# A change to a kernel

A Trainium2 kernel in Tile for eight cores. Each change is traced through the code before it is run; then its result is given, and at the end why.

## The inputs

From the reference program:

~~~python
D_MODEL = 1024
BATCH = 1
SEQ = 512
DEPTH = 2
RMS_EPS = 1e-6
NEG_INF = -1e30
Q_BLOCK = 128
GLA_HEADS = 4
GLA_DK = 64
GLA_DV = 128
GLA_GATE_RANK = 16
GLA_TAU = 16.0
GLA_CHUNK = 64
DSA_HEADS = 4
DSA_HEAD_DIM = 64
IDX_HEADS = 8
IDX_DIM = 32
DSA_TOPK = 256
MLA_HEADS = 4
MLA_Q_RANK = 192
MLA_KV_RANK = 128
MLA_NOPE_DIM = 64
MLA_ROPE_DIM = 32
MLA_V_DIM = 64
MLA_QK_DIM = MLA_NOPE_DIM + MLA_ROPE_DIM
ROPE_THETA = 10000.0
D_FF = 4 * D_MODEL
GLA_WIDTH = GLA_HEADS * GLA_DV
DSA_WIDTH = DSA_HEADS * DSA_HEAD_DIM
MLA_WIDTH = MLA_HEADS * MLA_V_DIM
D_MIX = GLA_WIDTH + DSA_WIDTH + MLA_WIDTH
IN_SPLITS = (
    GLA_HEADS * GLA_DK,
    GLA_HEADS * GLA_DK,
    GLA_WIDTH,
    GLA_WIDTH,
    GLA_GATE_RANK,
    DSA_WIDTH,
    DSA_WIDTH,
    DSA_WIDTH,
    IDX_HEADS * IDX_DIM,
    IDX_DIM,
    IDX_HEADS,
    MLA_Q_RANK,
    MLA_KV_RANK,
    MLA_ROPE_DIM,
)
D_IN = sum(IN_SPLITS)
kernel_name = "hybrid_gla_dsa_mla_parallel_heads"
~~~

The reference program's inputs, by name, type and shape, before any split over the cores:

~~~text
x: bfloat16 [1, 512, 1024]
attn_norm: bfloat16 [2, 1024]
w_in: bfloat16 [2, 1024, 2968]
gla_gate_up: bfloat16 [2, 16, 256]
gla_gate_bias: bfloat16 [2, 256]
gla_out_norm: bfloat16 [2, 4, 128]
dsa_q_norm: bfloat16 [2, 64]
dsa_k_norm: bfloat16 [2, 64]
dsa_out_norm: bfloat16 [2, 4, 64]
mla_q_latent_norm: bfloat16 [2, 192]
mla_kv_latent_norm: bfloat16 [2, 128]
mla_w_uq: bfloat16 [2, 192, 384]
mla_w_ukv: bfloat16 [2, 128, 512]
mla_q_norm: bfloat16 [2, 96]
mla_k_norm: bfloat16 [2, 96]
mla_out_norm: bfloat16 [2, 4, 64]
w_out: bfloat16 [2, 1024, 1024]
mlp_norm: bfloat16 [2, 1024]
w_up: bfloat16 [2, 1024, 4096]
w_down: bfloat16 [2, 4096, 1024]
~~~

## The kernel

This version passes the check below. Parts that the changes do not touch are left out, as marked.

~~~python
import numpy as np
import concourse.bass as bass
from concourse import mybir
ACT = mybir.ActivationFunctionType
ALU = mybir.AluOpType
AX = mybir.AxisListType
F32 = mybir.dt.float32
BF16 = mybir.dt.bfloat16
GROUPS = [list(range(8))]
NEG = -1e30
RING = 7
EPS = 1e-6
def input_shard_spec():
    return {"x": (None, ("core_a", "core_b", "hbm"), None)}
def _const_table():
    c = np.zeros((128, 712), np.float32)
    c[:, 0:128] = np.eye(128)
    i = np.arange(128)
    same = (i[:, None] // 64) == (i[None, :] // 64)
    a, b = i[:, None] % 64, i[None, :] % 64
    c[:, 128:256] = a == b
    c[:, 256:384] = (same & (a <= b)) / 16.0
# ... lines 23 to 48 left out
def kernel(tc, ins, outs):
    nc = tc.nc
    out = outs[0]
    V, S, P, T = nc.vector, nc.scalar, nc.gpsimd, nc.tensor
    ctab = nc.inline_tensor(_const_table(), name="ctab")
    rtab = nc.inline_tensor(_rank_table(), name="rtab")
    A_, B_ = slice(0, 64), slice(64, 128)
# ... lines 56 to 60 left out
    ):
        S.preload_act_table_set("natural_log_exp_and_others")
        def ps(name):
            return pp.tile([128, 512], F32, name=name, tag="ps")
        SHARED = {"sgm", "xg", "rl", "a32", "Lm", "Ld", "rr", "qw0", "qw1", "sqm", "sqd", "EE"}
        ALIAS = {"tmx": "az", "qdh": "pTs", "qmh": "pTs", "XA": "R2", "HA": "R1", "Z": "R1", "aT0": "R2", "aT0_": "pTs", "aT1_": "pTs", "src": "R3", "src0": "R2", "src1": "R3", "OT_hi": "hT_hi", "OT_lo": "hT_lo", "xo0": "iqs", "wt": "ke", "tsw": "la", "xo1": "qkg", "stt": "iqs", "mr": "acc", "st": "qkg", "gx": "qkd", "junk2": "junk"}
        def sb(shape, name, dt=F32, bufs=1):
            if name in SHARED:
                return sp.tile(shape, dt, name=name, tag="t2k", bufs=5)
            return sp.tile(shape, dt, name=name, tag=ALIAS.get(name, name), bufs=bufs)
        pid = nc.sync.partition_id()
        Xb = sb([128, 512], "Xb", BF16)
        xv = ins["x"][0].rearrange("q (h c) -> h q c", h=2)
        nc.sync.dma_start(out=Xb[A_, :], in_=xv[0])
        nc.sync.dma_start(out=Xb[B_, :], in_=xv[1])
        CT = cp.tile([128, 584], F32, name="CT")
        nc.scalar.dma_start(out=CT[:, 0:256], in_=ctab[:, 0:256])
        ident = CT[:, 0:128]
# ... lines 79 to 87 left out
        RT = cp.tile([128, 904], F32, name="RT")
        cm_idx = RT[:, 0:256]
        cmask = RT[:, 256:768]
# ... lines 91 to 94 left out
        identb = cp.tile([128, 128], BF16, name="identb")
        glT = cp.tile([17, 64], F32, name="glT")
        P.memset(glT[:], 1.0)
        def row(name, l, a=None, b=None):
            ap = ins[name][l:l + 1, :] if len(ins[name].shape) == 2 else ins[name][l:l + 1].rearrange("o a b -> o (a b)")
            return ap if a is None else ap[:, a:b]
        def load_small(l, e1, e2, e3):
            g = {}
            small = wp.tile([128, 1920], BF16, name=f"gains{l}", tag="gains")
            def ld(eng, off, rows, n, src):
                dst = small[rows, off:off + n]
                eng.dma_start(out=dst if src.shape[0] == 1 and len(src.shape) == 2 else dst.rearrange("p (a b) -> p a b", a=src.shape[1]),
                              in_=src.partition_broadcast(64) if len(src.shape) == 2 else src.broadcast_to([64] + list(src.shape[1:])))
                return small[:, off:off + n]
            ld(e1, 0, A_, 512, row("attn_norm", l, 0, 512))
            g["attn"] = ld(e1, 0, B_, 512, row("attn_norm", l, 512, 1024))
            ld(e2, 512, A_, 192, row("mla_q_latent_norm", l))
            ld(e2, 512, B_, 128, row("mla_kv_latent_norm", l))
            g["latfull"] = small[:, 512:704]
            ld(e3, 800, A_, 64, row("dsa_q_norm", l))
            g["dsaqk"] = ld(e3, 800, B_, 64, row("dsa_k_norm", l))
            uq0 = wp.tile([128, 384], BF16, name=f"uq0{l}", tag="uq0")
            e3.dma_start(out=uq0[:], in_=ins["mla_w_uq"][l, 0:128, :])
            uq1 = wp.tile([64, 384], BF16, name=f"uq1{l}", tag="uq1")
            e3.dma_start(out=uq1[:], in_=ins["mla_w_uq"][l, 128:192, :])
            ukv = wp.tile([128, 512], BF16, name=f"ukv{l}", tag="ukv")
            e3.dma_start(out=ukv[:], in_=ins["mla_w_ukv"][l])
            ld(e3, 704, A_, 96, row("mla_q_norm", l))
            g["mlaqk"] = ld(e3, 704, B_, 96, row("mla_k_norm", l))
            gu = wp.tile([17, 256], BF16, name=f"gu{l}", tag="gu")
            e3.dma_start(out=gu[0:16, :], in_=ins["gla_gate_up"][l])
            e3.dma_start(out=gu[16:17, :], in_=row("gla_gate_bias", l))
            g["glao"], g["dsao"], g["mlao"], g["mlp"] = small[:, 864:1120], small[:, 1120:1248], small[:, 1248:1376], small[:, 1376:1888]
            def late(e4):
                for e, rows in enumerate((A_, B_)):
                    ld(e4, 864, rows, 256, eo("gla_out_norm", e))
                    ld(e4, 1120, rows, 128, eo("dsa_out_norm", e))
                    ld(e4, 1248, rows, 128, eo("mla_out_norm", e))
                ld(e4, 1376, A_, 512, row("mlp_norm", l, 0, 512))
                ld(e4, 1376, B_, 512, row("mlp_norm", l, 512, 1024))
            def eo(name, e):
                return ins[name][l:l + 1, e::2, :]
            g["late"] = late
            guf = wp.tile([17, 256], F32, name=f"guf{l}", tag="guf")
            GC = wp.tile([128, 96], F32, name=f"GC{l}", tag="GC")
            GS = wp.tile([128, 32], F32, name=f"GS{l}", tag="GS")
            g.update(gu=gu, guf=guf, uq0=uq0, uq1=uq1, ukv=ukv, GC=GC, GS=GS)
            return g
        def prep_small(g):
            P.tensor_copy(g["guf"][:], g["gu"][:])
            mk = g["mlaqk"]
            P.tensor_copy(g["GC"][:, 0:64], mk[:, 0:64])
            P.tensor_tensor(g["GC"][:, 64:96], mk[:, 64:96], ropeC, ALU.mult)
            P.tensor_tensor(g["GS"][:, 0:16], mk[:, 80:96], ropeS[:, 0:16], ALU.mult)
            P.tensor_tensor(g["GS"][:, 16:32], mk[:, 64:80], ropeS[:, 16:32], ALU.mult)
        W = [None, None]
        WIN = (((2320, 2968), (1536, 1808)), ((1808, 2320), (0, 512)), ((512, 1536),))
        def load_in(l, which, gate=None):
            v = ins["w_in"][l].rearrange("(k p) c -> p k c", p=128)
            for i in which:
                t = wp.tile([128, 8, 1024], BF16, name=f"win{l}_{i}", tag="ring", bufs=RING)
                if gate is not None:
                    P.tensor_copy(t[0:1, :, ::512], gate)
                o = 0
                for a, b in WIN[i]:
                    n = 4 if b - a < 300 else 16 if b - a > 1000 else 8
                    for j in range(n):
                        ks = slice(j * 8 // n, j * 8 // n + max(8 // n, 1))
                        if n == 16:
                            c0 = a + j % 2 * 512
                            nc.sync.dma_start(out=t[:, ks, o + c0 - a:o + c0 - a + 512], in_=v[:, ks, c0:c0 + 512])
                            continue
                        nc.sync.dma_start(out=t[:, ks, o:o + b - a], in_=v[:, ks, a:b])
                    W[l].setdefault("win", []).append((t, a, b, o))
                    o += b - a
                    if l == 0 and a == 2320:
                        nc.sync.dma_start(out=RT[:, 0:256], in_=rtab[bass.ds(pid * 128, 128), 0:256])
                if l == 0 and i == 1:
                    nc.sync.dma_start(out=RT[:, 256:904], in_=rtab[bass.ds(pid * 128, 128), 256:904])
        def load_out(l, part=None, gate=None):
            if part in (None, 0):
                W[l]["wout"] = wp.tile([128, 8, 1024], BF16, name=f"wout{l}", tag="ring", bufs=RING)
            t = W[l]["wout"]
            wo = ins["w_out"][l]
            if gate is not None:
                for p0 in (0, 64):
                    P.tensor_copy(t[p0:p0 + 1, 0 if part is None else 4:8, 0:2], gate[p0:p0 + 1, 0:16 if part is None else 8].rearrange("p (a b) -> p a b", b=2))
            if part in (None, 0):
                for k in range(4):
                    nc.sync.dma_start(out=t[:, k, :], in_=wo[128 * k:128 * k + 128])
            if part in (None, 1):
                for j in range(2):
                    for pr in range(2):
                        r0 = 512 + j * 256 + pr * 128
                        nc.sync.dma_start(out=t[pr * 64:pr * 64 + 64, 4 + 2 * j:6 + 2 * j, :], in_=wo[r0:r0 + 128].rearrange("(e d) c -> d e c", e=2))
        def load_mlp_ts(l, gate):
            for key, src in (("up", ins["w_up"][l].rearrange("(k p) (b c) -> b p k c", p=128, b=4)),
                             ("dn", ins["w_down"][l].rearrange("(b k p) c -> b p k c", p=128, b=4))):
                W[l][key] = []
                for c in range(4):
                    t = wp.tile([128, 8, 1024], BF16, name=f"{key}{l}{c}", tag="ring", bufs=RING)
# ... lines 196 to 206 left out
        def load_mlp_tp(l, gate):
            t = wp.tile([128, 8192], BF16, name=f"mlp{l}", tag="ring", bufs=RING)
            P.tensor_copy(t[0:1, ::512], gate)
            up = t[:, 0:4096].rearrange("p (k c) -> p k c", k=8)
            dn = t[:, 4096:8192].rearrange("p (k c) -> p k c", k=4)
            us = ins["w_up"][l][:, bass.ds(pid * 512, 512)].rearrange("(k p) c -> p k c", p=128)
            ds = ins["w_down"][l][bass.ds(pid * 512, 512), :].rearrange("(k p) c -> p k c", p=128)
            for j in range(4):
                nc.sync.dma_start(out=up[:, 2 * j:2 * j + 2, :], in_=us[:, 2 * j:2 * j + 2, :])
            for j in range(4):
                nc.sync.dma_start(out=dn[:, j, :], in_=ds[:, j, :])
            W[l]["up"], W[l]["dn"] = up, dn
        W[0] = load_small(0, nc.scalar, nc.gpsimd, nc.gpsimd)
        nc.scalar.dma_start(out=CT[:, 256:584], in_=ctab[:, 256:584])
        load_in(0, (0, 1, 2))
        W[0]["late"](nc.sync)
        load_out(0, 0)
        V.tensor_copy(identb[:], ident)
        prep_small(W[0])
        X = Xb
        def rstd(ss, shape, scale, name, power=-0.5):
            t = sb(shape, name + "_l", bufs=1)
            r = sb(shape, name + "_r", bufs=1)
            S.activation(t[:], ss, ACT.Ln, bias=eps[0:shape[0]], scale=scale)
            S.activation(r[:], t[:], ACT.Exp, scale=power)
            return r
        def split(hi, lo, src):
            S.copy(hi, src)
            V.tensor_tensor(lo, src, hi, ALU.subtract)
        def norm_T(X, gain, npass, power):
            dt = F32 if npass == 2 else BF16
            xg = sb([128, 512], "xg", dt)
            V.tensor_tensor(xg[:], X[:], gain, ALU.mult)
            junk = sb([128, 512], "junk", BF16)
            ss = sb([128, 1], "ssx")
            S.activation(junk[:], X[:], ACT.Square, accum_out=ss[:])
            tp = pp.tile([128, 512], dt, name="hTps", tag="ps")
            for j in range(4):
                T.transpose(tp[:, j * 128:(j + 1) * 128], xg[:, j * 128:(j + 1) * 128], ident if npass == 2 else identb[:])
            p = ps("ssps")
            T.matmul(p[:, 0:1], lhsT=fold, rhs=ss[:], start=True, stop=True)
            hi = sb([128, 512], "hT_hi", BF16)
            S.copy(hi[:], tp[:])
            parts = [hi]
            if npass == 2:
                lo = sb([128, 512], "hT_lo", BF16)
                V.tensor_tensor(lo[:], tp[:], hi[:], ALU.subtract)
                parts.append(lo)
            r = rstd(p[:, 0:1], [128, 1], 1.0 / 1024, "rx", power)
            return parts, r
        def gather(cc, i, dst, src):
            inc = cc.remote_dma_broadcast_einops(dst, src, remote_sem=cc.sems[i], repeat="R p f -> S p R f")
            cc.wait_inc(cc.sems[i], inc, acquire=[dst])
        def exchange(cc, i, dst, src):
            inc = cc.remote_dma_broadcast_einops(dst, src, remote_sem=cc.sems[i], rearrange="R p S f -> S p R f")
            cc.wait_inc(cc.sems[i], inc, acquire=[dst])
        def warm(n):
            w = pp.tile([128, 512], F32, name="warm", tag="lg", bufs=2)
            for _ in range(n):
                T.matmul(w[:], lhsT=identb[:], rhs=W[1]["mlp"], start=True, stop=True)
        for l in range(2):
            g = W[l]
            mpass = 2 if l == 0 else 1
            IKA = sb([96, 8, 64], "IKA", BF16)
            R1 = sb([128, 8, 384 * mpass], "R1", BF16)[:]
            R2 = sb([128, 8, 256 * mpass], "R2", BF16)
            R3 = sb([128, 8, 258], "R3") if mpass == 2 else sb([128, 8, 260], "R3", BF16)
            ccm = tc.collective(replica_groups=GROUPS, shared_outs=[IKA[:], R1, R2[:], R3[:]], sems=4)
            cc = ccm.__enter__()
            if l == 0:
                MS = tc.manual_schedule(engines={mybir.EngineType.PE, mybir.EngineType.DVE, mybir.EngineType.Activation, mybir.EngineType.Pool})
                MS.__enter__()
            if l == 1:
                prep_small(g)
                warm(6)
            hh, r = norm_T(X, g["attn"], 2, -0.5)
            if l == 1:
                warm(3)
            kc = [slice(j * 128 + half * 64, j * 128 + half * 64 + 64) for half in range(2) for j in range(4)]
            hT = [[p_[:, c] for c in kc] for p_ in hh]
            def wcols(c0, c1, k):
                for t, a, b, o in g["win"]:
                    if a <= c0 and c1 <= b:
                        return t[:, k, o + c0 - a:o + c1 - a]
            def proj(name, a, b, npass=2, mid=None):
                p = ps(name)
                for t in range(npass):
                    for k in range(8):
                        if mid is not None and (t, k) == ((1, 0) if npass == 2 else (0, 4)):
                            mid()
                        st, sp_ = (t == 0 and k == 0), (t == npass - 1 and k == 7)
                        for rows, f in ((A_, a), (B_, b)):
                            rhs = f(k)
                            n = int(np.prod(rhs.shape[1:]))
                            o = p[rows, 0:n]
                            if len(rhs.shape) == 3:
                                o = o.rearrange("p (x y) -> p x y", x=rhs.shape[1])
                            T.matmul(o, lhsT=hT[t][k], rhs=rhs, start=st, stop=sp_)
                return p
            def cols(a, b):
                return lambda k: wcols(a, b, k)
            def heads(a, b, d, e):
                return lambda k: wcols(a, b, k).rearrange("p (x e d) -> p x e d", e=2, d=d)[:, :, e, :]
            n_ = mpass
# ... lines 311 to 315 left out
            IK = sb([96, 64], "IK", BF16)
            S.copy(IK[:], tk[0:96, 0:64])
            iqs = sb([64, 256], "iqs")
            V.tensor_scalar(iqs[:], psI[A_, 0:256], r[A_], None, ALU.mult)
            V.tensor_tensor(IK[32:64, :], tk[32:64, 0:64], IK[32:64, :], ALU.subtract)
            gather(cc, 0, IKA[:], IK[:])
            if l == 1:
                load_in(1, (2,), IKA[0:1, :, 0:2])
            iw2 = sb([128, 8], "iw2")
            V.tensor_scalar(iw2[A_, :], psI[B_, 32:40], r[B_], None, ALU.mult)
            V.tensor_scalar(iw2[B_, :], psI[B_, 32:40], r[B_], None, ALU.mult)
            tq = ps("tq")
            for h in range(8):
                T.transpose(tq[0:32, h * 64:(h + 1) * 64], iqs[:, h * 32:(h + 1) * 32], ident[A_, A_])
            psM = proj("psM", cols(2616, 2808), cols(2808, 2968), n_)
            psD = proj("psD", cols(1552, 1808), cols(1808, 2064), n_)
            junk2 = sb([128, 384], "junk2", BF16)
            IQ = sb([96, 512], "IQ", BF16)
            S.copy(IQ[0:32, :], tq[0:32, :])
            S.copy(IQ[32:64, :], tq[0:32, :])
            V.tensor_tensor(IQ[64:96, :], tq[0:32, :], IQ[0:32, :], ALU.subtract)
            ssl = sb([128, 1], "ssl")
            S.activation(junk2[A_, 0:192], psM[A_, 0:192], ACT.Square, scale=r[A_], accum_out=ssl[A_])
            S.activation(junk2[B_, 0:128], psM[B_, 0:128], ACT.Square, scale=r[B_], accum_out=ssl[B_])
            psDv = psD[:, 0:256].rearrange("p (h d) -> p h d", h=4)
            qkd = sb([128, 4, 64], "qkd")
            V.tensor_tensor(qkd[:], psDv, g["dsaqk"].unsqueeze(1).broadcast_to([128, 4, 64]), ALU.mult)
            rl_ = rstd(ssl[:], [128, 1], invlat, "rlat")
            sc_st = {"acc": cm_idx}
            def score_mm(hp):
                p = ps("idxs")
                for e in range(2):
                    h = hp * 2 + e
                    for kh in range(2):
                        T.matmul(p[kh * 64:kh * 64 + 64, e * 256:(e + 1) * 256], lhsT=IQ[:, h * 64:(h + 1) * 64],
                                 rhs=IKA[:, kh * 4:kh * 4 + 4, :], start=True, stop=True)
                rl = sb([128, 512], "rl")
                S.activation(rl[:], p[:], ACT.Relu)
                return rl
            def score_acc(hp, rl):
                for e in range(2):
                    h = hp * 2 + e
                    na = sb([128, 256], "acc", bufs=3)
                    V.scalar_tensor_tensor(na[:], rl[:, e * 256:(e + 1) * 256], iw2[:, h:h + 1], sc_st["acc"], ALU.mult, ALU.add)
                    sc_st["acc"] = na[:]
# ... lines 361 to 389 left out
            qdh = sb([128, n_, 4, 64], "qdh", BF16, bufs=2)
# ... lines 391 to 417 left out
            tkst = {"i": 0, "cur": acc}
            def step(n=1):
                for _ in range(n):
                    i = tkst["i"]
                    if i >= 16:
                        return
                    V.max(top[:, i * 8:(i + 1) * 8], tkst["cur"])
                    if i < 15:
                        nx = sb([128, 256], "mr", bufs=3)
                        V.match_replace(nx[:], top[:, i * 8:(i + 1) * 8], tkst["cur"], -3e38)
                        tkst["cur"] = nx[:]
                    tkst["i"] += 1
# ... lines 430 to 445 left out
            KW = 128 * n_
# ... lines 447 to 454 left out
            td = pp.tile([128, 512], BF16, name="td", tag="ps")
# ... lines 456 to 461 left out
            qmh = sb([128, n_, 4, 96], "qmh", BF16, bufs=2)
# ... lines 463 to 468 left out
            az = sb([128, 128], "az")
            S.activation(az[:], psZ[:, 0:128], ACT.Abs)
            S.activation(az[:], az[:], ACT.Exp, scale=-1.0)
            S.activation(az[:], az[:], ACT.Ln, bias=one_col)
            S2 = sb([128, 512], "S2")
            for a in range(2):
                for b in range(2):
                    S.copy(S2[a * 64:a * 64 + 64, b * 256:(b + 1) * 256], acc[b * 64:b * 64 + 64])
            psG = proj("psG", heads(0, 512, 64, 0), heads(0, 512, 64, 1), n_)
            step()
            la = sb([128, 128], "la")
            V.scalar_tensor_tensor(la[:], psZ[:, 0:128], 0.0, az[:], ALU.min, ALU.subtract)
            psB = ps("psB")
            T.matmul(psB[:, 0:128], lhsT=tri, rhs=la[:], start=True, stop=True)
# ... lines 483 to 497 left out
            tm = pp.tile([128, 1024], BF16, name="tm", tag="ps")
            def tm_T():
                for h in range(4):
                    for t in range(n_):
                        c0 = (h * n_ + t) * 128
                        T.transpose(tm[0:96, c0:c0 + 128], qmh[:, t, h, :], identb[:])
            psH = proj("psH", heads(512, 1536, 128, 0), heads(512, 1536, 128, 1), n_, tm_T)
            tmv = tm[0:96, 0:4 * KW].rearrange("p (a b e c) -> p a b e c", a=4, b=n_, e=2)
            S.copy(km, tmv[:, :, :, 1, :])
            gather(cc, 1, R1, pay1[:])
            step(1)
            EE = sb([128, 384], "EE")
            S.activation(EE[:, 256:384], psB[:, 128:256], ACT.Exp)
# ... lines 511 to 517 left out
            ke = sb([128, 128], "ke")
            V.scalar_tensor_tensor(ke[:], psG[:, 128:256], r[:], EE[:, 256:384], ALU.mult, ALU.mult)
            qkg = sb([128, 256], "qkg")
# ... lines 521 to 544 left out
            gx = sb([128, 256], "gx")
# ... lines 546 to 571 left out
            wt = sb([128, 2, 8, 8], "wt")
# ... lines 573 to 581 left out
            wl = sb([128, 2, 8], "wl")
            P.tensor_tensor(wl[:], wt[:, :, :, 0], gneg.unsqueeze(1).broadcast_to([128, 2, 8]), ALU.add)
            def logits(kind, pr):
                lg = pp.tile([128, 512], F32, name="lg" + kind, tag="lg", bufs=2) if kind == "d" else ps("lg")
                for e in range(2):
                    o = lg[e * 64:e * 64 + 64, :]
                    h = pr * 2 + e
                    if kind == "d":
                        q = qd[e * 64:e * 64 + 64, pr]
                        k = [R1[e * 64:e * 64 + 64, :, (pr * n_ + t) * 64: (pr * n_ + t) * 64 + 64] for t in range(n_)]
                    else:
                        q = qm[:, h]
                        k = [R1[0:96, :, KW + (h * n_ + t) * 64: KW + (h * n_ + t) * 64 + 64] for t in range(n_)]
                    T.matmul(o, lhsT=q[:, 0, :], rhs=k[0], start=True, stop=n_ == 1)
                    if n_ == 2:
                        T.matmul(o, lhsT=q[:, 0, :], rhs=k[1], start=False, stop=False)
                        T.matmul(o, lhsT=q[:, 1, :], rhs=k[0], start=False, stop=True)
                return lg
            OTh = sb([128, 512], "OT_hi", BF16)
            OTl = sb([128, 512], "OT_lo", BF16) if n_ == 2 else None
            def out_T(c0, srcs):
                n = len(srcs) * 128
                tp = ps("tO")
                for j, o in enumerate(srcs):
                    T.transpose(tp[:, j * 128:(j + 1) * 128], o, ident)
                S.copy(OTh[:, c0:c0 + n], tp[:, 0:n])
                if n_ == 2:
                    V.tensor_tensor(OTl[:, c0:c0 + n], tp[:, 0:n], OTh[:, c0:c0 + n], ALU.subtract)
            def out_mm(pX, ks, last):
                for i, k in enumerate(ks):
                    for t in range(n_):
                        for hf in range(2):
                            T.matmul(pX[hf * 64:hf * 64 + 64, :], lhsT=(OTh, OTl)[t][:, k * 64:(k + 1) * 64], rhs=g["wout"][:, k, hf * 512:(hf + 1) * 512],
                                     start=False, stop=last and i == len(ks) - 1 and t == n_ - 1)
            class Att:
                pass
            def att_soft(kind, lgs, mask, pr, A):
                scale = 0.125 if kind == "d" else 96 ** -0.5
                if pr == 0:
                    A.mx = sb([128, 2], "mx" + kind)
                    A.mn = sb([128, 2], "mn" + kind)
                    A.sm = sb([128, 2], "sm" + kind)
                    A.pb = []
                L = sb([128, 512], "L" + kind)
                V.tensor_tensor_reduce(L[:], lgs[pr][:], mask, 1.0, -3e38, ALU.add, ALU.max, A.mx[:, pr:pr + 1])
                V.tensor_scalar(A.mn[:, pr:pr + 1], A.mx[:, pr:pr + 1], -scale, None, ALU.mult)
                pb = sb([128, 512], "pb", BF16, bufs=2)
                S.activation(pb[:], L[:], ACT.Exp, bias=A.mn[:, pr:pr + 1], scale=scale, accum_out=A.sm[:, pr:pr + 1])
                A.pb.append(pb)
            def att_T(kind, pr, A, eng):
                b0 = 0 if kind == "d" else 64
                tp = pp.tile([128, 1024], BF16, name="pT", tag="ps")
                for s_ in range(8):
                    T.transpose(tp[b0:b0 + 64, s_ * 128:(s_ + 1) * 128], A.pb[pr][:, s_ * 64:(s_ + 1) * 64], identb[:])
                pT = sb([128, 1024], "pTs", BF16, bufs=2)
                if eng == "h":
                    S.copy(pT[b0:b0 + 64, 0:512], tp[b0:b0 + 64, 0:512])
                    V.tensor_copy(pT[b0:b0 + 64, 512:1024], tp[b0:b0 + 64, 512:1024])
                elif eng == "a":
                    S.copy(pT[b0:b0 + 64], tp[b0:b0 + 64])
                else:
                    V.tensor_copy(pT[b0:b0 + 64], tp[b0:b0 + 64])
                return pT
            def att_pv(kind, pr, pT, po):
                b0 = 0 if kind == "d" else 64
                w = 64 * n_
                for s_ in range(8):
                    for e in range(2):
                        h = pr * 2 + e
                        rv = R2[b0:b0 + 64, s_, :].rearrange("p (a b) -> p a b", a=n_)[:, :, h * 64:(h + 1) * 64]
                        T.matmul(po[e * 64:e * 64 + 64, pr * w:pr * w + w].rearrange("p (a b) -> p a b", a=n_),
                                 lhsT=pT[b0:b0 + 64, s_ * 128 + e * 64: s_ * 128 + e * 64 + 64], rhs=rv, start=s_ == 0, stop=s_ == 7)
            def att_y(kind, A, po):
                if n_ == 2:
                    y = sb([128, 2, 64], "y" + kind)
                    V.tensor_reduce(y[:], po[:, 0:256].rearrange("p (x t d) -> p x d t", x=2, t=2), AX.X, ALU.add)
                    A.y = y[:]
                else:
                    y = sb([128, 2, 64], "y" + kind)
                    V.tensor_tensor(y[:], po[:, 0:128].rearrange("p (x d) -> p x d", x=2), A.ri[:].unsqueeze(2).broadcast_to([128, 2, 64]), ALU.mult)
                    A.y = y[:]
                ss = sb([128, 2], "sa" + kind)
                jk = sb([128, 64], "jk")
                for pr in range(2):
                    sc_ = A.ri[:, pr:pr + 1] if n_ == 2 else 1.0
                    V.scalar_tensor_tensor(jk[:], A.y[:, pr, :], sc_, A.y[:, pr, :], ALU.mult, ALU.mult, accum_out=ss[:, pr:pr + 1])
                if n_ == 2:
                    V.tensor_tensor(ss[:], ss[:], A.ri[:], ALU.mult)
                A.ra = rstd(ss[:], [128, 2], 1.0 / 64, "ra" + kind)
            def att_o(kind, A):
                fo = A.ra
                if n_ == 2:
                    fo = sb([128, 2], "fo" + kind)
                    V.tensor_tensor(fo[:], A.ra[:], A.ri[:], ALU.mult)
                gg = g["dsao"] if kind == "d" else g["mlao"]
                O = sb([128, 128], "O" + kind)
                for pr in range(2):
                    V.scalar_tensor_tensor(O[:, pr * 64:pr * 64 + 64], A.y[:, pr, :], fo[:, pr:pr + 1], gg[:, pr * 64:pr * 64 + 64], ALU.mult, ALU.mult)
                return O
            def att_ri(kind, A):
                A.ri = sb([128, 2], "ri" + kind)
                V.reciprocal(A.ri[:], A.sm[:])
            lgm = [logits("m", pr) for pr in range(2)]
            lgd = [logits("d", pr) for pr in range(2)]
            M = Att()
            step(13 - tkst["i"])
            att_soft("m", lgm, cmask, 0, M)
            step()
            att_soft("m", lgm, cmask, 1, M)
            S.activation(wl[:], wl[:], ACT.Exp)
            step()
            tsw = sb([128, 128], "tsw")
            S.copy(tsw[A_, 0:120], top[B_, 0:120])
            S.copy(tsw[B_, 0:120], top[A_, 0:120])
            step(16)
            qws = []
            for e in range(2):
# ... lines 699 to 705 left out
            po = ps("po")
# ... lines 707 to 709 left out
            V.tensor_copy(tsw[B_, 120:128], top[A_, 120:128])
            tmx = sb([128, 128], "tmx")
            thr = sb([128, 1], "thr")
            V.tensor_tensor(tmx[:], top[:], tsw[:, ::-1], ALU.max)
            V.tensor_reduce(thr[:], tmx[:], AX.X, ALU.min)
            V.tensor_scalar(thr[:], thr[:], -1e29, None, ALU.max)
            SM = S2
            V.tensor_scalar(SM[:], S2[:], thr[:], NEG, ALU.is_lt, ALU.mult)
            att_ri("m", M)
            D = Att()
            att_soft("d", lgd, SM[:], 0, D)
            att_soft("d", lgd, SM[:], 1, D)
            psOi = [ps("psOi") for pr in range(2)]
            for m in range(7):
                for pr in range(2):
                    pa = slice(pr * 64, pr * 64 + 64)
                    for e in range(2):
                        T.matmul(psOi[pr][e * 64:e * 64 + 64, 0:128], lhsT=qws[e][pa, m, :], rhs=R3[pa, m, e * 128:(e + 1) * 128], start=m == 0, stop=m == 6)
            att_y("m", M, po)
            for pr in range(2):
                V.tensor_tensor(og[:, pr, :], psOi[pr][:, 0:128], og[:, pr, :], ALU.add)
            sso = sb([128, 2], "sso")
            for pr in range(2):
                V.tensor_tensor_reduce(junk2[:, 0:128], og[:, pr, :], og[:, pr, :], 1.0, 0.0, ALU.mult, ALU.add, sso[:, pr:pr + 1])
            ro = rstd(sso[:], [128, 2], 1.0 / 128, "ro")
            Om = att_o("m", M)
            pd0 = att_T("d", 0, D, "h")
            pd1 = att_T("d", 1, D, "v")
            out_T(384, [Om[:]])
            for pr in range(2):
                V.scalar_tensor_tensor(og[:, pr, :], og[:, pr, :], ro[:, pr:pr + 1], sg[:, pr * 128:pr * 128 + 128], ALU.mult, ALU.mult)
            att_ri("d", D)
            po = ps("po")
            att_pv("d", 0, pd0, po)
            out_T(0, [og[:, 0, :], og[:, 1, :]])
            att_pv("d", 1, pd1, po)
            pX = ps("pX")
            T.matmul(pX[:], lhsT=identb[:] if X.dtype == BF16 else ident, rhs=X[:], start=True, stop=False)
            out_mm(pX, [6, 7], False)
            att_y("d", D, po)
            out_mm(pX, [0, 1, 2, 3], False)
            Od = att_o("d", D)
            out_T(256, [Od[:]])
            out_mm(pX, [4, 5], True)
            if l == 1:
                HA = sb([128, 8, 512], "HA", BF16)
                ccm = tc.collective(replica_groups=GROUPS, shared_outs=[HA[:]], sems=1)
                cc = ccm.__enter__()
            hh, r2 = norm_T(pX, g["mlp"], mpass, -1.0)
            if l == 1:
                warm(14)
            X2 = sb([128, 512], "X", bufs=2)
            V.tensor_copy(X2[:], pX[:])
            X = X2
# ... lines 764 to 768 left out
            if l == 0:
                hT = [[p_[:, c] for c in kc] for p_ in hh]
                load_in(1, (0, 1))
                aT_ = sb([128, 2, 2048], "aT0", BF16)
                aT = [aT_[:, 0, :], aT_[:, 1, :]]
                dt = F32 if mpass == 2 else BF16
                idn = ident if mpass == 2 else identb[:]
                def up(b):
                    p = ps("pU")
                    for t in range(mpass):
                        for k in range(8):
                            for hf in range(2):
                                T.matmul(p[hf * 64:hf * 64 + 64, :], lhsT=hT[t][k], rhs=g["up"][b][:, k, hf * 512:(hf + 1) * 512],
                                         start=(k == 0 and t == 0), stop=(k == 7 and t == mpass - 1))
                    rr = sb([128, 512], "rr")
                    S.activation(rr[:], p[:], ACT.Relu)
                    a32 = sb([128, 512], "a32", dt)
                    V.tensor_tensor(a32[:], rr[:], rr[:], ALU.mult)
                    return a32
                def up_T(b, a32):
                    tp = pp.tile([128, 512], dt, name="tU", tag="ps")
                    for j in range(4):
                        T.transpose(tp[:, j * 128:(j + 1) * 128], a32[:, j * 128:(j + 1) * 128], idn)
                    hi = aT[0][:, b * 512:(b + 1) * 512]
                    S.copy(hi, tp[:])
                    if mpass == 2:
                        V.tensor_tensor(aT[1][:, b * 512:(b + 1) * 512], tp[:], hi, ALU.subtract)
                def down(b):
                    for hf2 in range(2):
                        for j in range(4):
                            for t in range(mpass):
                                for hf in range(2):
                                    T.matmul(pX[hf * 64:hf * 64 + 64, :], lhsT=aT[t][:, b * 512 + j * 128 + hf2 * 64: b * 512 + j * 128 + hf2 * 64 + 64],
                                             rhs=g["dn"][b][:, hf2 * 4 + j, hf * 512:(hf + 1) * 512],
                                             start=(t == 0 and b == 0 and hf2 == 0 and j == 0), stop=(t == mpass - 1 and b == 3 and hf2 == 1 and j == 3))
# ... lines 804 to 815 left out
                X2 = sb([128, 512], "X", bufs=2)
                V.scalar_tensor_tensor(X2[:], pX[:], r2[:], X[:], ALU.mult, ALU.add)
                X = X2
            else:
                gather(cc, 0, HA[:], hh[0][:])
                ccm.__exit__(None, None, None)
                aTs = [sb([128, 2, 512], f"aT{i}_", BF16, bufs=2) for i in range(2)]
                pus = [ps("pU") for f in range(4)]
                for f in range(4):
                    for k in range(8):
                        T.matmul(pus[f][:].rearrange("p (r q) -> p r q", r=8), lhsT=g["up"][:, k, f * 128:(f + 1) * 128], rhs=HA[:, :, kc[k]],
                                 start=k == 0, stop=k == 7)
                    rr = sb([128, 512], "rr")
                    S.activation(rr[:], pus[f][:], ACT.Relu)
                    V.tensor_tensor(aTs[f // 2][:, f % 2, :], rr[:], rr[:], ALU.mult)
                Z = sb([128, 2, 8, 256], "Z", BF16)
                srcs = sb([128, 2, 8, 256], "src", BF16)
                XA = sb([128, 2, 8, 256], "XA", BF16)
                with tc.collective(replica_groups=GROUPS, shared_outs=[Z[:, 0], Z[:, 1], XA[:, 0], XA[:, 1]], sems=4) as cc:
                    for c in range(2):
                        src = srcs[:, c]
                        for r_ in range(4):
                            p = ps("pD")
                            for e in range(2):
                                q0 = (2 * r_ + e) * 64
                                for k in range(4):
                                    for hf in range(2):
                                        T.matmul(p[hf * 64:hf * 64 + 64, e * 256:(e + 1) * 256], lhsT=aTs[k // 2][:, k % 2, q0:q0 + 64],
                                                 rhs=g["dn"][:, k, hf * 512 + c * 256:hf * 512 + c * 256 + 256],
                                                 start=k == 0, stop=k == 3)
                            dst = src[:, 2 * r_:2 * r_ + 2, :]
                            pv_ = p[:].rearrange("p (a b) -> p a b", a=2)
                            if r_ % 2:
                                V.tensor_copy(dst, pv_)
                            else:
                                S.copy(dst, pv_)
                        exchange(cc, c, Z[:, c], src)
                    for c in range(2):
                        cs = slice(c * 256, (c + 1) * 256)
                        pz = ps("pz")
                        for r_ in range(8):
                            T.matmul(pz[:, 0:256], lhsT=identb[:], rhs=Z[:, c, r_, :], start=r_ == 0, stop=r_ == 7)
                        xo = sb([128, 256], f"xo{c}", BF16)
                        V.scalar_tensor_tensor(xo[:], pz[:, 0:256], r2[:], X[:, cs], ALU.mult, ALU.add)
                        gather(cc, 2 + c, XA[:, c], xo[:])
                        ov = out[0].rearrange("(r q) (h c) -> h q r c", r=8, h=2)[:, :, :, cs]
                        nc.sync.dma_start(out=ov[0], in_=XA[0:64, c])
                        nc.scalar.dma_start(out=ov[1], in_=XA[64:128, c])
~~~

## The check

Each version is built for the chip and then run in the instruction-level simulator with its race detector on. The run must end, and the outputs must be finite and agree with the reference within bounds. A version can fail by a data race, a semaphore race, a deadlock, NaN or inf, wrong values, a read of memory that it has not written, or a refusal by the build. The simulator fills memory that was never written with NaN and refuses most reads of bytes that still belong to an earlier tile. Tile gives a tile its slot at its first write; tiles of one tag take their slots in the order in which the code first writes them, while other ready work may be reordered; a deadlock over slots is found when the kernel is built.

## Change 1, to the kernel above

~~~diff
--- before.py
+++ after.py
@@ -63,7 +63,7 @@
         def ps(name):
             return pp.tile([128, 512], F32, name=name, tag="ps")
         SHARED = {"sgm", "xg", "rl", "a32", "Lm", "Ld", "rr", "qw0", "qw1", "sqm", "sqd", "EE"}
-        ALIAS = {"tmx": "az", "qdh": "pTs", "qmh": "pTs", "XA": "R2", "HA": "R1", "Z": "R1", "aT0": "R2", "aT0_": "pTs", "aT1_": "pTs", "src": "R3", "src0": "R2", "src1": "R3", "OT_hi": "hT_hi", "OT_lo": "hT_lo", "xo0": "iqs", "wt": "ke", "tsw": "la", "xo1": "qkg", "stt": "iqs", "mr": "acc", "st": "qkg", "gx": "qkd", "junk2": "junk"}
+        ALIAS = {"Xh": "Xb", "Xl": "hT_lo", "tmx": "az", "qdh": "pTs", "qmh": "pTs", "XA": "R2", "HA": "R1", "Z": "R1", "aT0": "R2", "aT0_": "pTs", "aT1_": "pTs", "src": "R3", "src0": "R2", "src1": "R3", "OT_hi": "hT_hi", "OT_lo": "hT_lo", "xo0": "iqs", "wt": "ke", "tsw": "la", "xo1": "qkg", "stt": "iqs", "mr": "acc", "st": "qkg", "gx": "qkd", "junk2": "junk"}
         def sb(shape, name, dt=F32, bufs=1):
             if name in SHARED:
                 return sp.tile(shape, dt, name=name, tag="t2k", bufs=5)
@@ -219,8 +219,8 @@
         W[0] = load_small(0, nc.scalar, nc.gpsimd, nc.gpsimd)
         nc.scalar.dma_start(out=CT[:, 256:584], in_=ctab[:, 256:584])
         load_in(0, (0, 1, 2))
+        load_out(0, 0)
         W[0]["late"](nc.sync)
-        load_out(0, 0)
         V.tensor_copy(identb[:], ident)
         prep_small(W[0])
         X = Xb
@@ -246,7 +246,11 @@
             p = ps("ssps")
             T.matmul(p[:, 0:1], lhsT=fold, rhs=ss[:], start=True, stop=True)
             hi = sb([128, 512], "hT_hi", BF16)
-            S.copy(hi[:], tp[:])
+            if npass == 1:
+                S.copy(hi[:, 0:256], tp[:, 0:256])
+                S.copy(hi[:, 256:512], tp[:, 256:512])
+            else:
+                S.copy(hi[:], tp[:])
             parts = [hi]
             if npass == 2:
                 lo = sb([128, 512], "hT_lo", BF16)
@@ -282,6 +286,9 @@
             hh, r = norm_T(X, g["attn"], 2, -0.5)
             if l == 1:
                 warm(3)
+                Xh = sb([128, 512], "Xh", BF16)
+                Xl = sb([128, 512], "Xl", BF16)
+                P.tensor_copy(Xh[:], X[:])
             kc = [slice(j * 128 + half * 64, j * 128 + half * 64 + 64) for half in range(2) for j in range(4)]
             hT = [[p_[:, c] for c in kc] for p_ in hh]
             def wcols(c0, c1, k):
@@ -321,6 +328,7 @@
             gather(cc, 0, IKA[:], IK[:])
             if l == 1:
                 load_in(1, (2,), IKA[0:1, :, 0:2])
+                P.tensor_tensor(Xl[:], X[:], Xh[:], ALU.subtract)
             iw2 = sb([128, 8], "iw2")
             V.tensor_scalar(iw2[A_, :], psI[B_, 32:40], r[B_], None, ALU.mult)
             V.tensor_scalar(iw2[B_, :], psI[B_, 32:40], r[B_], None, ALU.mult)
@@ -330,10 +338,14 @@
             psM = proj("psM", cols(2616, 2808), cols(2808, 2968), n_)
             psD = proj("psD", cols(1552, 1808), cols(1808, 2064), n_)
             junk2 = sb([128, 384], "junk2", BF16)
-            IQ = sb([96, 512], "IQ", BF16)
-            S.copy(IQ[0:32, :], tq[0:32, :])
-            S.copy(IQ[32:64, :], tq[0:32, :])
-            V.tensor_tensor(IQ[64:96, :], tq[0:32, :], IQ[0:32, :], ALU.subtract)
+            IQs = []
+            for b in range(2):
+                IQ = sb([96, 256], f"IQ{b}", BF16)
+                tqb = tq[0:32, b * 256:(b + 1) * 256]
+                S.copy(IQ[0:32, :], tqb)
+                S.copy(IQ[32:64, :], tqb)
+                V.tensor_tensor(IQ[64:96, :], tqb, IQ[0:32, :], ALU.subtract)
+                IQs.append(IQ)
             ssl = sb([128, 1], "ssl")
             S.activation(junk2[A_, 0:192], psM[A_, 0:192], ACT.Square, scale=r[A_], accum_out=ssl[A_])
             S.activation(junk2[B_, 0:128], psM[B_, 0:128], ACT.Square, scale=r[B_], accum_out=ssl[B_])
@@ -347,7 +359,7 @@
                 for e in range(2):
                     h = hp * 2 + e
                     for kh in range(2):
-                        T.matmul(p[kh * 64:kh * 64 + 64, e * 256:(e + 1) * 256], lhsT=IQ[:, h * 64:(h + 1) * 64],
+                        T.matmul(p[kh * 64:kh * 64 + 64, e * 256:(e + 1) * 256], lhsT=IQs[h // 4][:, h % 4 * 64:h % 4 * 64 + 64],
                                  rhs=IKA[:, kh * 4:kh * 4 + 4, :], start=True, stop=True)
                 rl = sb([128, 512], "rl")
                 S.activation(rl[:], p[:], ACT.Relu)
@@ -474,6 +486,7 @@
             for a in range(2):
                 for b in range(2):
                     S.copy(S2[a * 64:a * 64 + 64, b * 256:(b + 1) * 256], acc[b * 64:b * 64 + 64])
+            P.tensor_tensor(S2[:], S2[:], cmask, ALU.add)
             psG = proj("psG", heads(0, 512, 64, 0), heads(0, 512, 64, 1), n_)
             step()
             la = sb([128, 128], "la")
@@ -501,7 +514,8 @@
                     for t in range(n_):
                         c0 = (h * n_ + t) * 128
                         T.transpose(tm[0:96, c0:c0 + 128], qmh[:, t, h, :], identb[:])
-            psH = proj("psH", heads(512, 1536, 128, 0), heads(512, 1536, 128, 1), n_, tm_T)
+            tm_T()
+            psH = proj("psH", heads(512, 1536, 128, 0), heads(512, 1536, 128, 1), n_)
             tmv = tm[0:96, 0:4 * KW].rearrange("p (a b e c) -> p a b e c", a=4, b=n_, e=2)
             S.copy(km, tmv[:, :, :, 1, :])
             gather(cc, 1, R1, pay1[:])
@@ -651,7 +665,7 @@
                         rv = R2[b0:b0 + 64, s_, :].rearrange("p (a b) -> p a b", a=n_)[:, :, h * 64:(h + 1) * 64]
                         T.matmul(po[e * 64:e * 64 + 64, pr * w:pr * w + w].rearrange("p (a b) -> p a b", a=n_),
                                  lhsT=pT[b0:b0 + 64, s_ * 128 + e * 64: s_ * 128 + e * 64 + 64], rhs=rv, start=s_ == 0, stop=s_ == 7)
-            def att_y(kind, A, po):
+            def att_y(kind, A, po, fin=True):
                 if n_ == 2:
                     y = sb([128, 2, 64], "y" + kind)
                     V.tensor_reduce(y[:], po[:, 0:256].rearrange("p (x t d) -> p x d t", x=2, t=2), AX.X, ALU.add)
@@ -667,7 +681,9 @@
                     V.scalar_tensor_tensor(jk[:], A.y[:, pr, :], sc_, A.y[:, pr, :], ALU.mult, ALU.mult, accum_out=ss[:, pr:pr + 1])
                 if n_ == 2:
                     V.tensor_tensor(ss[:], ss[:], A.ri[:], ALU.mult)
-                A.ra = rstd(ss[:], [128, 2], 1.0 / 64, "ra" + kind)
+                A.ss = ss[:]
+                if fin:
+                    A.ra = rstd(ss[:], [128, 2], 1.0 / 64, "ra" + kind)
             def att_o(kind, A):
                 fo = A.ra
                 if n_ == 2:
@@ -684,13 +700,17 @@
             lgm = [logits("m", pr) for pr in range(2)]
             lgd = [logits("d", pr) for pr in range(2)]
             M = Att()
-            step(13 - tkst["i"])
+            if n_ == 1:
+                S.activation(wl[:], wl[:], ACT.Exp)
+            step((13 if n_ == 2 else 12) - tkst["i"])
             att_soft("m", lgm, cmask, 0, M)
             step()
             att_soft("m", lgm, cmask, 1, M)
-            S.activation(wl[:], wl[:], ACT.Exp)
+            if n_ == 2:
+                S.activation(wl[:], wl[:], ACT.Exp)
             step()
             tsw = sb([128, 128], "tsw")
+            step(15 - tkst["i"])
             S.copy(tsw[A_, 0:120], top[B_, 0:120])
             S.copy(tsw[B_, 0:120], top[A_, 0:120])
             step(16)
@@ -712,10 +732,8 @@
             thr = sb([128, 1], "thr")
             V.tensor_tensor(tmx[:], top[:], tsw[:, ::-1], ALU.max)
             V.tensor_reduce(thr[:], tmx[:], AX.X, ALU.min)
-            V.tensor_scalar(thr[:], thr[:], -1e29, None, ALU.max)
             SM = S2
             V.tensor_scalar(SM[:], S2[:], thr[:], NEG, ALU.is_lt, ALU.mult)
-            att_ri("m", M)
             D = Att()
             att_soft("d", lgd, SM[:], 0, D)
             att_soft("d", lgd, SM[:], 1, D)
@@ -725,26 +743,29 @@
                     pa = slice(pr * 64, pr * 64 + 64)
                     for e in range(2):
                         T.matmul(psOi[pr][e * 64:e * 64 + 64, 0:128], lhsT=qws[e][pa, m, :], rhs=R3[pa, m, e * 128:(e + 1) * 128], start=m == 0, stop=m == 6)
-            att_y("m", M, po)
+            att_ri("m", M)
+            att_y("m", M, po, False)
             for pr in range(2):
                 V.tensor_tensor(og[:, pr, :], psOi[pr][:, 0:128], og[:, pr, :], ALU.add)
+            pd0 = att_T("d", 0, D, "h")
             sso = sb([128, 2], "sso")
             for pr in range(2):
                 V.tensor_tensor_reduce(junk2[:, 0:128], og[:, pr, :], og[:, pr, :], 1.0, 0.0, ALU.mult, ALU.add, sso[:, pr:pr + 1])
+            pd1 = att_T("d", 1, D, "v")
+            M.ra = rstd(M.ss, [128, 2], 1.0 / 64, "ram")
             ro = rstd(sso[:], [128, 2], 1.0 / 128, "ro")
             Om = att_o("m", M)
-            pd0 = att_T("d", 0, D, "h")
-            pd1 = att_T("d", 1, D, "v")
-            out_T(384, [Om[:]])
             for pr in range(2):
                 V.scalar_tensor_tensor(og[:, pr, :], og[:, pr, :], ro[:, pr:pr + 1], sg[:, pr * 128:pr * 128 + 128], ALU.mult, ALU.mult)
             att_ri("d", D)
+            pX = ps("pX")
+            for i_, xr in enumerate((X,) if l == 0 else (Xh, Xl)):
+                T.matmul(pX[:], lhsT=identb[:], rhs=xr[:], start=i_ == 0, stop=False)
             po = ps("po")
             att_pv("d", 0, pd0, po)
+            att_pv("d", 1, pd1, po)
+            out_T(384, [Om[:]])
             out_T(0, [og[:, 0, :], og[:, 1, :]])
-            att_pv("d", 1, pd1, po)
-            pX = ps("pX")
-            T.matmul(pX[:], lhsT=identb[:] if X.dtype == BF16 else ident, rhs=X[:], start=True, stop=False)
             out_mm(pX, [6, 7], False)
             att_y("d", D, po)
             out_mm(pX, [0, 1, 2, 3], False)
@@ -752,8 +773,8 @@
             out_T(256, [Od[:]])
             out_mm(pX, [4, 5], True)
             if l == 1:
-                HA = sb([128, 8, 512], "HA", BF16)
-                ccm = tc.collective(replica_groups=GROUPS, shared_outs=[HA[:]], sems=1)
+                HA = sb([128, 2, 8, 256], "HA", BF16)
+                ccm = tc.collective(replica_groups=GROUPS, shared_outs=[HA[:]], sems=2)
                 cc = ccm.__enter__()
             hh, r2 = norm_T(pX, g["mlp"], mpass, -1.0)
             if l == 1:
@@ -817,47 +838,56 @@
                 V.scalar_tensor_tensor(X2[:], pX[:], r2[:], X[:], ALU.mult, ALU.add)
                 X = X2
             else:
-                gather(cc, 0, HA[:], hh[0][:])
+                gather(cc, 0, HA[:, 0], hh[0][:, 0:256])
+                gather(cc, 1, HA[:, 1], hh[0][:, 256:512])
                 ccm.__exit__(None, None, None)
                 aTs = [sb([128, 2, 512], f"aT{i}_", BF16, bufs=2) for i in range(2)]
                 pus = [ps("pU") for f in range(4)]
-                for f in range(4):
-                    for k in range(8):
-                        T.matmul(pus[f][:].rearrange("p (r q) -> p r q", r=8), lhsT=g["up"][:, k, f * 128:(f + 1) * 128], rhs=HA[:, :, kc[k]],
-                                 start=k == 0, stop=k == 7)
-                    rr = sb([128, 512], "rr")
-                    S.activation(rr[:], pus[f][:], ACT.Relu)
-                    V.tensor_tensor(aTs[f // 2][:, f % 2, :], rr[:], rr[:], ALU.mult)
-                Z = sb([128, 2, 8, 256], "Z", BF16)
-                srcs = sb([128, 2, 8, 256], "src", BF16)
-                XA = sb([128, 2, 8, 256], "XA", BF16)
-                with tc.collective(replica_groups=GROUPS, shared_outs=[Z[:, 0], Z[:, 1], XA[:, 0], XA[:, 1]], sems=4) as cc:
-                    for c in range(2):
-                        src = srcs[:, c]
+                for part in range(2):
+                    ks = [k for k in range(8) if kc[k].start // 256 == part]
+                    for f in range(4):
+                        for i_, k in enumerate(ks):
+                            lo_ = kc[k].start - part * 256
+                            T.matmul(pus[f][:].rearrange("p (r q) -> p r q", r=8), lhsT=g["up"][:, k, f * 128:(f + 1) * 128], rhs=HA[:, part, :, lo_:lo_ + 64],
+                                     start=part == 0 and i_ == 0, stop=part == 1 and i_ == 3)
+                        if part:
+                            rr = sb([128, 512], "rr")
+                            S.activation(rr[:], pus[f][:], ACT.Relu)
+                            V.tensor_tensor(aTs[f // 2][:, f % 2, :], rr[:], rr[:], ALU.mult)
+                CS = ((0, 192), (192, 192), (384, 128))
+                Z = sb([128, 4096], "Z", BF16)
+                srcs = sb([128, 4096], "src", BF16)
+                XA = sb([128, 4096], "XA", BF16)
+                def piece(t, c):
+                    c0, w = CS[c]
+                    return t[:, 8 * c0:8 * (c0 + w)].rearrange("p (r c) -> p r c", r=8)
+                with tc.collective(replica_groups=GROUPS, shared_outs=[Z[:], XA[:]], sems=6) as cc:
+                    for c, (c0, w) in enumerate(CS):
+                        src = piece(srcs, c)
                         for r_ in range(4):
                             p = ps("pD")
                             for e in range(2):
                                 q0 = (2 * r_ + e) * 64
                                 for k in range(4):
                                     for hf in range(2):
-                                        T.matmul(p[hf * 64:hf * 64 + 64, e * 256:(e + 1) * 256], lhsT=aTs[k // 2][:, k % 2, q0:q0 + 64],
-                                                 rhs=g["dn"][:, k, hf * 512 + c * 256:hf * 512 + c * 256 + 256],
+                                        T.matmul(p[hf * 64:hf * 64 + 64, e * w:(e + 1) * w], lhsT=aTs[k // 2][:, k % 2, q0:q0 + 64],
+                                                 rhs=g["dn"][:, k, hf * 512 + c0:hf * 512 + c0 + w],
                                                  start=k == 0, stop=k == 3)
                             dst = src[:, 2 * r_:2 * r_ + 2, :]
-                            pv_ = p[:].rearrange("p (a b) -> p a b", a=2)
+                            pv_ = p[:, 0:2 * w].rearrange("p (a b) -> p a b", a=2)
                             if r_ % 2:
                                 V.tensor_copy(dst, pv_)
                             else:
                                 S.copy(dst, pv_)
-                        exchange(cc, c, Z[:, c], src)
-                    for c in range(2):
-                        cs = slice(c * 256, (c + 1) * 256)
+                        exchange(cc, c, piece(Z, c), src)
+                    for c, (c0, w) in enumerate(CS):
+                        cs = slice(c0, c0 + w)
                         pz = ps("pz")
                         for r_ in range(8):
-                            T.matmul(pz[:, 0:256], lhsT=identb[:], rhs=Z[:, c, r_, :], start=r_ == 0, stop=r_ == 7)
-                        xo = sb([128, 256], f"xo{c}", BF16)
-                        V.scalar_tensor_tensor(xo[:], pz[:, 0:256], r2[:], X[:, cs], ALU.mult, ALU.add)
-                        gather(cc, 2 + c, XA[:, c], xo[:])
+                            T.matmul(pz[:, 0:w], lhsT=identb[:], rhs=piece(Z, c)[:, r_, :], start=r_ == 0, stop=r_ == 7)
+                        xo = sb([128, 256], f"xo{c % 2}", BF16)
+                        V.scalar_tensor_tensor(xo[:, 0:w], pz[:, 0:w], r2[:], X[:, cs], ALU.mult, ALU.add)
+                        gather(cc, 3 + c, piece(XA, c), xo[:, 0:w])
                         ov = out[0].rearrange("(r q) (h c) -> h q r c", r=8, h=2)[:, :, :, cs]
-                        nc.sync.dma_start(out=ov[0], in_=XA[0:64, c])
-                        nc.scalar.dma_start(out=ov[1], in_=XA[64:128, c])
+                        nc.sync.dma_start(out=ov[0], in_=piece(XA, c)[0:64])
+                        nc.scalar.dma_start(out=ov[1], in_=piece(XA, c)[64:128])
~~~

### Trace

1. Hunks in order.
- ALIAS: `Xh` goes to tag `Xb`, `Xl` to tag `hT_lo`.
- `load_out(0, 0)` now precedes `W[0]["late"]` (sync queue only).
- `norm_T` with npass 1: `hi` is copied in two halves.
- Layer 1: `Xh` = bf16 of X, and `Xl` = X - Xh, both on Pool.
- `IQ` [96,512] becomes `IQ0`, `IQ1` [96,256].
- `S2` gets `cmask` added on Pool; the clamp of `thr` is gone.
- `tm_T` now runs before `psH`, not inside it.
- `att_y` may defer its rstd; the `wl` Exp and the `step` counts move.
- `att_ri`, `att_T`, `pX`, `att_pv` and `out_T` are reordered.
- `HA` becomes [128,2,8,256], with two gathers and 2 semaphores.
- The up matmuls run in two parts over four open PSUM tiles.
- `Z`, `srcs`, `XA` become [128,4096] in pieces of 192, 192, 128, with 6 semaphores.

2. `Xh` on tag `Xb`, one slot. Does anything still read `Xb` in layer 1? In layer 0 X is `Xb` until `X2` is set after `norm_T(pX, ...)`; the last printed read of `Xb` is the `pX` identity matmul. Layer 1 holds X in tag `X`, F32. `Xh` is written by `P.tensor_copy(Xh[:], X[:])` before its read in `pX`. Same shape and dtype, so no growth.

3. `Xl` on tag `hT_lo`. First writes in order: layer 0 lo, `OT_lo`, MLP lo; layer 1 attention lo, `Xl`. In layer 1 `OTl` is None and the MLP norm has npass 1, so nothing follows. Could a layer-1 projection read lo after `Xl` is due? psM, psD, psG and psH pass `n_` = 1 and read only `hT[0]`. The index projection precedes `gather(cc, 0, ...)`, hence `Xl`. Some projections lie in omitted lines (311 to 315 and others); one with npass 2 placed later would hold the slot. That cannot be settled from the printed code. The Pool subtract itself has SBUF operands and mixed dtypes, as `GC` does in `prep_small`.

4. `pX` is now `identb` times (X,) or (Xh, Xl), flags start at `i_ == 0`, stop False. Layer 0 X is bf16, matching `identb`. Layer 1 adds Xh + Xl, which restores X to about 16 bits. `out_mm` continues with start=False into that bank. Other matmuls intervening (`po`, `tO`) have their own tiles and banks, so their first-matmul clears do not touch `pX`; the Trainium skill's PSUM page puts the clear at one bank by the quadrants written.

5. `IQs`: `h // 4` and `h % 4 * 64`. h = 0: tile 0, cols 0:64. h = 3: tile 0, 192:256. h = 4: tile 1, 0:64. h = 7: tile 1, 192:256. The source `tq[0:32, b*256:(b+1)*256]` holds heads 4b to 4b+3. All 96 rows are written for each. Two 512-byte tiles replace one of 1024 bytes.

6. `S2` mask. Layout: `S2[a*64+q, b*256+...]` takes key half b, and `cmask` is used with `lgm`, whose 512 columns run over eight ranks of 64, in the same order. Is dropping the clamp safe? The scores start from `cm_idx`; at -1e30 an added score is below fp32 resolution, so a masked score stays at that value. For an early query the threshold can be -1e30 itself. Without the extra add, `is_lt` would be false for masked keys. With it they are near -2e30, below the threshold, so they get NEG; allowed keys are above it. `top` is taken from `acc`, not `S2`, so the threshold is unshifted. For late queries the threshold is a real score, and again masked keys fall below. The rank table is left out, so the exact value of `cmask` is unseen, but `att_soft("m", ...)` already uses it as the causal mask. No finite overflow occurs: -2e30 is far from the fp32 limit. Pool touches only SBUF here, as it must, and reads after the `S.copy` writes through Tile's dependency.

7. `tm_T` before `psH`. Both tiles take tag `ps`, formerly `psH` then `tm`, now the reverse. Both were live together before, and both needed slots before any later PE work. Does a slot release depend on `psH`? Formerly `tm` obtained its slot with `psH` half done, so the two releases did not require either result. `qmh` is written in an earlier block. The transposes do not need `psH`.

8. Step counts. n_ = 2: to 13, 14, 15, then `step(15 - 15)` does nothing. n_ = 1: 12, 13, 14, then one more to 15. Before `S.copy(tsw[A_, 0:120], top[B_, 0:120])`, 15 rounds give 120 columns. If more rounds were done already, `range` of a negative count is empty. `step(16)` completes round 15 for columns 120:128. `wl` is exponentiated once in each branch, after the Pool add that writes it.

9. Attention reorder. `att_ri("m", M)` stands before `att_y("m", M, po, False)`, which reads `A.ri`; `M.ss` is set before `M.ra = rstd(M.ss, ...)`, and `att_o("m", M)` follows. `sam` and `sad` differ by kind, so D does not overwrite M's sums. `pd0` uses `pTs`, 2 slots: the m tiles are consumed by earlier pv matmuls (lines 707 to 709 are left out), then pd0, pd1. Under layer 0's manual order, DVE reaches pd0's half copy after the `og` adds; PE's pd0 transposes follow the `psOi` matmuls that feed those adds. If pd0 waits for a PSUM slot, `att_y` and the `og` adds release `po` and `psOi`, and neither waits on pd0. Then `pX`, `po` and `tO` run: `po` is read by `att_y("d")` after the `out_T` subtracts, which need only finished `Om` and `og`. No cycle.

10. `HA`. `kc` starts are 0, 128, 256, 384, 64, 192, 320, 448. Part 0 takes k = 0, 1, 4, 5 with `lo_` 0, 128, 64, 192; part 1 takes 2, 3, 6, 7 with the same offsets. Each has four, so stop at part 1, `i_ == 3` is the eighth matmul. Each `HA[:, part]` is [128,8,256], matching "S p R f". Four `pus` tiles are now open together. Is tag `ps` deep enough? In the earlier code psB, psG, tm and psH were live at once, all with later reads, so at least four slots exist; layer 1's `pX` is released by `norm_T` and the X2 copy, with the later `X` in SBUF. Separate banks keep the accumulation groups apart.

11. The tail. Pieces in columns: 0:1536, 1536:3072, 3072:4096; total 4096, no overlap. PSUM `pD`: e=0 cols 0:192, e=1 192:384; last piece 0:128, 128:256. Group e=0 ends before e=1 starts in that bank, so the clear harms nothing, bits not data. `dn` columns reach 512 + 384 + 128 = 1024. Semaphores: exchanges 0 to 2, gathers 3 to 5, of 6, each used once. Bytes: 8192 each, as before, for tags R1, R3, R2.

12. `xo0` is reused at c = 2 with one slot. Can DVE overwrite it while gather 3 is sending? The DMA read of `xo[:, 0:w]` is an access of the tile, and Tile's release waits on all accessors. Gather 3's progress does not need the third piece's `xo`, so no cycle. `shared_outs=[Z[:], XA[:]]` covers every piece; acquiring a sub-view of a listed output is the one builder behaviour not shown.

13. Forecast: a pass. The riskiest new access is the write of `Xl` into the slot of layer 1's lo, closed as far as printed by `n_` = 1 in the later projections; next is the dropped clamp, closed by `P.tensor_tensor(S2[:], S2[:], cmask, ALU.add)`. If it fails, a slot deadlock over `hT_lo` or a collective rule on sub-views is likeliest.

Verdict before the run: it passes the check (chance of passing: 80 in 100).

### Result

The version passed the check.

## Why change 1 passed

A near version read memory that it had not written, or went out of bounds:

~~~text
concourse.bass_interp.WorkerFailure: Worker process crashed during simulation: 1 (exit code 1), 5 (exit code 1), 8 (exit code 1)
Worker 1 raised RuntimeError: Attempt to read data for sbuf tensor top_1792 (id: 238) accessed memory that's potentially conflicting with
- top_466 (line 70, id: 69)
(The other workers' errors are in this exception's `raised`, and on stderr.)
~~~

From that version to this one:

~~~diff
--- before.py
+++ after.py
@@ -711,4 +711,5 @@
             step()
             tsw = sb([128, 128], "tsw")
+            step(15 - tkst["i"])
             S.copy(tsw[A_, 0:120], top[B_, 0:120])
             S.copy(tsw[B_, 0:120], top[A_, 0:120])
~~~

The tightest place is `S.copy(tsw[A_, 0:120], top[B_, 0:120])`. Each round of `step` writes eight columns, `top[:, i * 8:(i + 1) * 8]`, so 120 columns need 15 rounds. With `n_ == 2` the calls reach 13, 14 and 15. With `n_ == 1` the first call goes only to 12, and two single steps give 14, that is columns 0:112. The added `step(15 - tkst["i"])` runs round index 14 and writes 112:120 before the copies. In layer 0 it does nothing.

The near version lacks only that line. Its copies read 112:120 of layer 1's `top` while the writer, `step(16)`, still stands later in the code, and Tile orders a read only after writes traced before it. The message agrees: a read of `top_1792` met bytes of `top_466`, likely layer 0's tile in the same slot. It names the tile but not the instruction, but the two copies are the only instructions between the added line and `step(16)`, so they are the readers that the line repairs. The kernel before the change was safe because `step(13 - tkst["i"])` gave 13, 14, 15 in both layers.

The deciding rule, that a tile's bytes must be written under its own name before most reads of them, comes from the check and the message. What a chip would compute from the stale columns is not run.

The trace in hindsight. Step 8 decided the case: it counted 12, 13, 14 "then one more to 15" for `n_` = 1 and 120 columns for 15 rounds, and both recount correctly. Step 13 named `Xl` as the riskiest access, while the near run shows the round count was one line from failing; step 8 had closed it all the same.

The pass settles two doubts for the simulator: the `hT_lo` slot of step 3, which rested on left-out projections, and the acquired sub-views of step 12. Step 6 rested on the left-out rank table, and step 9 on the left-out lines of the m attention.

To carry over. When a change lowers the number of rounds run before a partial read of a tile in one layer only, count for each layer the columns written before that read against the columns read.
